# Weight-block sums for the seven-product matmuls staged in DRAM by accumulating DMAs, with `run_first`, `run` and `enter` rewired to load them

A Trainium2 kernel in Tile, reviewed for correctness before it was run.

## The reference

~~~python
import math
import jax, jax.numpy as jnp
from jax import lax
import numpy as np
D_MODEL = 1024
BATCH = 1
SEQ = 512
DEPTH = 2
N_MIXERS = 2
N_HEADS = 4
QK_DIM = D_MODEL // (2 * N_HEADS)
V_DIM = D_MODEL // N_HEADS
CHUNK = 128
GATE_CAP = 15.0
CONV_WIDTH = 3
D_FF = 4 * D_MODEL
EPS = 1e-6
N_MLSTM_LAYERS = (DEPTH + 1) // 2
N_CONV_LAYERS = DEPTH // 2
QK_COLS = N_HEADS * QK_DIM
MLSTM_IN = 2 * QK_COLS + 2 * D_MODEL + 2 * N_HEADS
CONV_IN = 3 * D_MODEL
kernel_name = "hybrid_mlstm_shortconv_sqrelu"
def rms_norm(x, g):
    xf = x.astype(jnp.float32)
    y = xf * lax.rsqrt(jnp.mean(xf * xf, axis=-1, keepdims=True) + EPS)
    return (y * g.astype(jnp.float32)).astype(x.dtype)
def mlstm_mixer(x, w_in, b_gates, g_hnorm, w_out):
    B_, S, _ = x.shape
    nc = S // CHUNK
    proj = x @ w_in
    q, k, v, o, gates = jnp.split(
        proj, [QK_COLS, 2 * QK_COLS, 2 * QK_COLS + D_MODEL, 2 * QK_COLS + 2 * D_MODEL], axis=-1)
    f32 = jnp.float32
    q = q.astype(f32).reshape(B_, S, N_HEADS, QK_DIM).transpose(0, 2, 1, 3)
    k = (k.astype(f32) * (QK_DIM ** -0.5)).reshape(B_, S, N_HEADS, QK_DIM).transpose(0, 2, 1, 3)
    v = v.astype(f32).reshape(B_, S, N_HEADS, V_DIM).transpose(0, 2, 1, 3)
    gates = gates.astype(f32) + b_gates.astype(f32)
    gates = GATE_CAP * jnp.tanh(gates / GATE_CAP)
    ig = gates[..., :N_HEADS].transpose(0, 2, 1)
    logf = jax.nn.log_sigmoid(gates[..., N_HEADS:]).transpose(0, 2, 1)
    qc = q.reshape(B_, N_HEADS, nc, CHUNK, QK_DIM)
    kc = k.reshape(B_, N_HEADS, nc, CHUNK, QK_DIM)
    vc = v.reshape(B_, N_HEADS, nc, CHUNK, V_DIM)
    igc = ig.reshape(B_, N_HEADS, nc, CHUNK)
    bcum = jnp.cumsum(logf.reshape(B_, N_HEADS, nc, CHUNK), axis=-1)
    b_last = bcum[..., -1]
    log_w = b_last[..., None] - bcum + igc
    m_loc = jnp.max(log_w, axis=-1)
    w = jnp.exp(log_w - m_loc[..., None])
    kv_loc = jnp.einsum('bhcl,bhcld,bhcle->bhcde', w, kc, vc)
    n_loc = jnp.einsum('bhcl,bhcld->bhcd', w, kc)
    def step(carry, inp):
        C, n, m = carry
        bl, ml, kvl, nl = inp
        m_new = jnp.maximum(bl + m, ml)
        a = jnp.exp(bl + m - m_new)
        s = jnp.exp(ml - m_new)
        C_new = a[..., None, None] * C + s[..., None, None] * kvl
        n_new = a[..., None] * n + s[..., None] * nl
        return (C_new, n_new, m_new), (C, n, m)
    init = (jnp.zeros((B_, N_HEADS, QK_DIM, V_DIM), f32),
            jnp.zeros((B_, N_HEADS, QK_DIM), f32),
            jnp.zeros((B_, N_HEADS), f32))
    xs = (jnp.moveaxis(b_last, 2, 0), jnp.moveaxis(m_loc, 2, 0),
          jnp.moveaxis(kv_loc, 2, 0), jnp.moveaxis(n_loc, 2, 0))
    _, (C_prev, n_prev, m_prev) = lax.scan(step, init, xs)
    C_prev = jnp.moveaxis(C_prev, 0, 2)
    n_prev = jnp.moveaxis(n_prev, 0, 2)
    m_prev = jnp.moveaxis(m_prev, 0, 2)
    causal = jnp.tril(jnp.ones((CHUNK, CHUNK), dtype=bool))
    logD = bcum[..., :, None] - bcum[..., None, :] + igc[..., None, :]
    logD = jnp.where(causal, logD, -jnp.inf)
    log_inter = bcum + m_prev[..., None]
    m_t = jnp.maximum(jnp.max(logD, axis=-1), log_inter)
    Dm = jnp.exp(logD - m_t[..., None])
    scores = jnp.einsum('bhcld,bhcsd->bhcls', qc, kc) * Dm
    inter = jnp.exp(log_inter - m_t)
    num = (jnp.einsum('bhcls,bhcse->bhcle', scores, vc)
           + inter[..., None] * jnp.einsum('bhcld,bhcde->bhcle', qc, C_prev))
    den = jnp.sum(scores, axis=-1) + inter * jnp.einsum('bhcld,bhcd->bhcl', qc, n_prev)
    h = num / jnp.maximum(jnp.abs(den), jnp.exp(-m_t))[..., None]
    h = h.reshape(B_, N_HEADS, S, V_DIM).transpose(0, 2, 1, 3)
    h = h * lax.rsqrt(jnp.mean(h * h, axis=-1, keepdims=True) + EPS)
    h = h * g_hnorm.astype(f32).reshape(N_HEADS, V_DIM)
    h = jax.nn.sigmoid(o.astype(f32)) * h.reshape(B_, S, D_MODEL)
    return h.astype(x.dtype) @ w_out
def short_conv_mixer(x, w_in, w_conv, w_out):
    proj = x @ w_in
    bgate, cgate, xh = jnp.split(proj, 3, axis=-1)
    u = cgate * xh
    conv = lax.conv_general_dilated(
        u, w_conv[:, None, :].astype(u.dtype), window_strides=(1,),
        padding=[(CONV_WIDTH - 1, 0)],
        dimension_numbers=('NWC', 'WIO', 'NWC'),
        feature_group_count=D_MODEL)
    return (bgate * conv) @ w_out
def sqrelu_mlp(x, w_up, w_down):
    h = jax.nn.relu(x @ w_up)
    return (h * h) @ w_down
def setup_inputs(seed: int = 0) -> dict:
    key = jax.random.key(seed)
    ks = jax.random.split(key, 12)
    f32 = jnp.float32
    x = jax.random.normal(ks[0], (BATCH, SEQ, D_MODEL), f32)
    norm_g = 1.0 + 0.05 * jax.random.normal(ks[1], (DEPTH, 4, D_MODEL), f32)
    w_in_mlstm = jax.random.normal(ks[2], (N_MLSTM_LAYERS, D_MODEL, MLSTM_IN), f32) * D_MODEL ** -0.5
    i_bias = -3.0 + 0.1 * jax.random.normal(ks[3], (N_MLSTM_LAYERS, N_HEADS), f32)
    f_bias = (jnp.linspace(3.0, 6.0, N_HEADS, dtype=f32)[None, :]
              + 0.1 * jax.random.normal(ks[4], (N_MLSTM_LAYERS, N_HEADS), f32))
    b_gates_mlstm = jnp.concatenate([i_bias, f_bias], axis=-1)
    g_hnorm = 1.0 + 0.05 * jax.random.normal(ks[5], (N_MLSTM_LAYERS, D_MODEL), f32)
    w_out_mlstm = jax.random.normal(ks[6], (N_MLSTM_LAYERS, D_MODEL, D_MODEL), f32) * D_MODEL ** -0.5
    w_in_conv = jax.random.normal(ks[7], (N_CONV_LAYERS, D_MODEL, CONV_IN), f32) * D_MODEL ** -0.5
    w_conv = jax.random.normal(ks[8], (N_CONV_LAYERS, CONV_WIDTH, D_MODEL), f32) * CONV_WIDTH ** -0.5
    w_out_conv = jax.random.normal(ks[9], (N_CONV_LAYERS, D_MODEL, D_MODEL), f32) * D_MODEL ** -0.5
    w_mlp_up = jax.random.normal(ks[10], (DEPTH, D_MODEL, D_FF), f32) * D_MODEL ** -0.5
    w_mlp_down = jax.random.normal(ks[11], (DEPTH, D_FF, D_MODEL), f32) * D_FF ** -0.5
    return {"x": x, "norm_g": norm_g, "w_in_mlstm": w_in_mlstm, "b_gates_mlstm": b_gates_mlstm,
            "g_hnorm": g_hnorm, "w_out_mlstm": w_out_mlstm, "w_in_conv": w_in_conv,
            "w_conv": w_conv, "w_out_conv": w_out_conv, "w_mlp_up": w_mlp_up,
            "w_mlp_down": w_mlp_down}
def reference(x, norm_g, w_in_mlstm, b_gates_mlstm, g_hnorm, w_out_mlstm, w_in_conv,
              w_conv, w_out_conv, w_mlp_up, w_mlp_down):
    for i in range(DEPTH):
        g = norm_g[i]
        j = i // N_MIXERS
        h = rms_norm(x, g[0])
        if i % N_MIXERS == 0:
            h = mlstm_mixer(h, w_in_mlstm[j], b_gates_mlstm[j], g_hnorm[j], w_out_mlstm[j])
        else:
            h = short_conv_mixer(h, w_in_conv[j], w_conv[j], w_out_conv[j])
        x = x + rms_norm(h, g[1])
        h = sqrelu_mlp(rms_norm(x, g[2]), w_mlp_up[i], w_mlp_down[i])
        x = x + rms_norm(h, g[3])
    return x
_drawn_inputs = setup_inputs
def setup_inputs(seed=0):
    import zlib
    import numpy as np
    out = dict(_drawn_inputs(seed))
    spreads = {}
    factors = {}
    for name, (base, spread) in spreads.items():
        noise = np.random.default_rng([zlib.crc32(name.encode()), seed]).standard_normal(out[name].shape)
        drawn = base * np.exp(spread * noise) if base else spread * noise
        out[name] = __import__('jax').numpy.asarray(drawn.astype(out[name].dtype))
    for name, factor in factors.items():
        out[name] = (out[name] * factor).astype(out[name].dtype)
    return out
~~~

## The kernel before

This version passed the check below.

~~~python
from contextlib import ExitStack
import concourse.bass as bass
import concourse.tile as tile
from concourse import mybir
from concourse.masks import make_identity
from concourse._compat import with_exitstack
F32 = mybir.dt.float32
F32R = mybir.dt.float32r
BF16 = mybir.dt.bfloat16
AF = mybir.ActivationFunctionType
ALU = mybir.AluOpType
P = 128
D = 1024
S = 512
NT = S // P
KO = D // P
H = 4
DK = 128
DV = 256
VA = DV + 1
QK = H * DK
FF = 4 * D
G = 4
CAP = 15.0
EPS = 1e-6
NU = 15
NHB = 4
NRAW = 7
NT2 = 8
LATE = 10.4
BLOCK = 5.2
PROD = 2.86
AHEAD = 3
@with_exitstack
def tile_hybrid_trunk(
    ctx: ExitStack,
    tc: tile.TileContext,
    x: bass.AP,
    norm_g: bass.AP,
    w_in_mlstm: bass.AP,
    b_gates: bass.AP,
    g_hnorm: bass.AP,
    w_out_mlstm: bass.AP,
    w_in_conv: bass.AP,
    w_conv: bass.AP,
    w_out_conv: bass.AP,
    w_up: bass.AP,
    w_dn: bass.AP,
    out: bass.AP,
):
    nc = tc.nc
    x2, out2 = x[0], out[0]
    const = ctx.enter_context(tc.tile_pool(name="const", bufs=1))
    big = ctx.enter_context(tc.tile_pool(name="big", bufs=1))
    ps = ctx.enter_context(tc.tile_pool(name="ps", bufs=1, space=bass.MemoryType.PSUM))
    dram = ctx.enter_context(tc.tile_pool(name="dram", bufs=1, space=bass.MemoryType.DRAM))
    def psum(tag, bufs):
        return ps.tile([P, 512], F32, tag=tag, name=tag, bufs=bufs)
    def pu():
        return psum("pu", 4)
    def pd():
        return psum("pd", 2)
    def pt():
        return psum("pt", 2)
    def half_kb(dtype=F32, n=512):
        return big.tile([P, n], dtype, tag="t2", name="t2", bufs=NT2)
    def split(dst_hi, dst_lo, src):
        hi = nc.scalar.copy(dst_hi, src)
        lo = nc.vector.tensor_tensor(
            out=dst_lo, in0=src, in1=dst_hi.bitcast(F32), op=ALU.subtract
        )
        return hi.ins, lo.ins
    def unit(shape, dtype=F32):
        return big.tile([P] + shape, dtype, tag="u", name="u", bufs=NU)
    def pair(dtype=F32R):
        return big.tile([P, 2, 2, 2, 256], dtype, tag="hb", name="hb", bufs=NHB)
    def raw_tile(shape, dtype=F32):
        return big.tile([P] + shape, dtype, tag="raw", name="raw", bufs=NRAW)
    def load(src, a):
        raw = raw_tile([1024])
        nc.sync.dma_start(raw.rearrange("p (a b) -> p a b", a=a), src)
        return raw
    def piece(src, a):
        return halved(load(src, a), a)
    def halved(raw, a):
        w = unit([2, 1024], F32R)
        split(w[:, 0, :], w[:, 1, :], raw)
        return w.rearrange("p s (a b) -> p s a b", a=a)
    def cols_piece(wm, c0):
        return piece(wm[:, c0 : c0 + P].rearrange("(ko p) m -> p ko m", p=P), KO)
    def mm3(o, lhs, rhs, first, last):
        lh, ll = lhs
        rh, rl = rhs
        nc.tensor.matmul(o, lh, rh, start=first, stop=False, skip_group_check=True)
        nc.tensor.matmul(o, lh, rl, start=False, stop=False, skip_group_check=True)
        nc.tensor.matmul(o, ll, rh, start=False, stop=last, skip_group_check=True)
    def rows_of(hT, k, t):
        c = (t % 2) * P
        return [hT[k // 2][:, i, t // 2, k % 2, c : c + P] for i in range(2)]
    def proj_T(o, w, xT, t0, t1):
        for ko in range(KO):
            if ko % 2 == 0:
                step(BLOCK * (t1 - t0) / NT / 4)
            mm3(
                o[:, t0 * P : t1 * P],
                (w[:, 0, ko, :], w[:, 1, ko, :]),
                [xT.f[i][ko // 4][:, ko % 4, t0 * P : t1 * P] for i in range(2)],
                ko == 0,
                ko == KO - 1,
            )
    queue = []
    def put_off(us, fn):
        queue.append([us, fn])
    def step(us):
        for item in queue:
            item[0] -= us
        while queue and queue[0][0] <= 0:
            queue.pop(0)[1]()
    def flush(n=0):
        while len(queue) > n:
            queue.pop(0)[1]()
    ident = const.tile([P, P], F32, name="ident")
    make_identity(nc, ident)
    mhalf = const.tile([P, 2], F32, name="mhalf")
    nc.vector.memset(mhalf, -0.5)
    def gain(i, k):
        g = const.tile([P, D], F32, tag="gain", name="gain", bufs=2)
        nc.gpsimd.dma_start(g, norm_g[i, k].partition_broadcast(P))
        return g
    def small(n=1):
        return const.tile([P, n], F32, tag="small", name="small", bufs=16)
    def rstd_of(ms, n=2):
        r = small()
        nc.vector.scalar_tensor_tensor(
            out=r, in0=ms[:, 0:1], scalar=EPS, in1=ms[:, 1:2], op0=ALU.add, op1=ALU.add
        )
        for i in range(2, n):
            nc.vector.tensor_tensor(out=r, in0=r, in1=ms[:, i : i + 1], op=ALU.add)
        nc.gpsimd.tensor_tensor(out=r, in0=r, in1=mhalf[:, 0:1], op=ALU.pow)
        return r
    def junk(n):
        return big.tile([P, n], BF16, tag="junk", name="junk", bufs=1)
    def part_ms(src, ms, i):
        n = src.shape[-1]
        nc.scalar.activation(
            junk(n), src, AF.Square, scale=float(D) ** -0.5, accum_out=ms[:, i : i + 1]
        )
    class Plain:
        def __init__(self):
            self.f = [[unit([4, S], F32R) for _ in range(2)] for _ in range(2)]
        def take(self, t, q, tp):
            c = slice(t * P, (t + 1) * P)
            return split(
                self.f[0][q][:, :, c], self.f[1][q][:, :, c], tp.rearrange("p (k n) -> p k n", k=4)
            )
    class Seven:
        def __init__(self):
            self.f = {}
            self.keep = [None, None]
            self.first = None
        def part(self, name, c, src):
            if name not in self.f:
                self.f[name] = unit([2, 4, 256], F32R)
            f = self.f[name]
            split(f[:, 0, :, c], f[:, 1, :, c], src)
        def take(self, t, q, tp):
            c = slice((t % 2) * P, (t % 2 + 1) * P)
            a = tp.rearrange("p (k n) -> p k n", k=4)
            if t < 2:
                if t == 0:
                    self.keep[q] = raw_tile([4, 256])
                self.part(("a11", "a12")[q], c, a)
                nc.scalar.copy(self.keep[q][:, :, c], a)
                return
            if q == 0:
                self.first = a
                return
            tt = nc.vector.tensor_tensor
            k0, k1 = (k[:, :, c] for k in self.keep)
            def temp():
                return half_kb().rearrange("p (k n) -> p k n", k=4)
            p1, r3 = temp(), temp()
            self.part("a22", c, a)
            nc.scalar.copy(p1, a)
            tt(out=p1, in0=self.first, in1=p1, op=ALU.subtract)
            tt(out=r3, in0=self.first, in1=k0, op=ALU.subtract)
            self.part("p1", c, p1)
            tt(out=k0, in0=k0, in1=p1, op=ALU.subtract)
            self.part("n2", c, k0)
            self.part("r3", c, r3)
            tt(out=k1, in0=k1, in1=k0, op=ALU.subtract)
            self.part("p4", c, k1)
    def halves(n=2):
        return [slice(i * D // n, (i + 1) * D // n) for i in range(n)]
    def pre_norm(t, xt, g, xT, late):
        ms = small(2)
        for hf, hs in enumerate(halves()):
            part_ms(xt[:, hs], ms, hf)
        r = rstd_of(ms)
        xns = []
        for hs, gh in zip(halves(), g if isinstance(g, list) else [g[:, hs] for hs in halves()]):
            xn = half_kb()
            ins = nc.vector.scalar_tensor_tensor(
                out=xn, in0=xt[:, hs], scalar=r, in1=gh, op0=ALU.mult, op1=ALU.mult
            )
            xns.append(xn)
        def turn():
            for q, xn in enumerate(xns):
                tp = pt()
                for k in range(4):
                    nc.tensor.transpose(
                        tp[:, k * P : (k + 1) * P], xn[:, k * P : (k + 1) * P], ident
                    )
                last = xT.take(t, q, tp)
            return last
        if late is None:
            return ins.ins, turn
        put_off(late, turn)
    def add_normed(yg, ms, xt, store):
        r = rstd_of(ms, len(yg))
        for hs, y in yg:
            nc.vector.scalar_tensor_tensor(
                out=xt[:, hs], in0=y, scalar=r, in1=xt[:, hs], op0=ALU.mult, op1=ALU.add
            )
            if store is not None:
                nc.sync.dma_start(store[:, hs], xt[:, hs])
    def last_product(wm, r0, hT, g, tail, accs=None, ends=False, ahead=None):
        flush()
        ws = {}
        parts = [halves() for _ in range(NT)]
        if ends:
            parts[NT - 1] = halves()[:1] + halves(4)[2:]
        ygs = [[] for _ in range(NT)]
        mss = [None] * NT
        def ks(o, t, cs, k0, k1):
            hf, c0 = divmod(cs.start, 512)
            n = cs.stop - cs.start
            for k in range(k0, k1):
                w = ws[hf][k // 2]
                mm3(
                    o[:, 0:n],
                    rows_of(hT, k, t),
                    (w[:, 0, k % 2, c0 : c0 + n], w[:, 1, k % 2, c0 : c0 + n]),
                    k == 0,
                    k == KO - 1,
                )
        def done(o, t, cs):
            n = cs.stop - cs.start
            step(BLOCK * n / 512)
            i = len(ygs[t])
            if i == 0:
                mss[t] = small(len(parts[t]))
            yg = half_kb(n=n) if accs is None else accs[t][:, cs]
            ygs[t].append((cs, yg))
            last = i == len(parts[t]) - 1
            o = o[:, 0:n]
            if accs is None:
                part_ms(o, mss[t], i)
                nc.vector.tensor_tensor(out=yg, in0=o, in1=g[:, cs], op=ALU.mult)
            else:
                y = accs[t][:, cs]
                nc.vector.tensor_tensor(out=y, in0=y, in1=o, op=ALU.add)
                part_ms(y, mss[t], i)
                eng = nc.vector if ends and t == NT - 1 else nc.gpsimd
                eng.tensor_tensor(out=yg, in0=y, in1=g[:, cs], op=ALU.mult)
            if last:
                tail(t, ygs[t], mss[t])
        for hf in range(2):
            ws[hf] = [
                piece(
                    wm[r0 + 2 * i * P : r0 + 2 * (i + 1) * P, halves()[hf]].rearrange(
                        "(k p) m -> p k m", p=P
                    ),
                    2,
                )
                for i in range(4)
            ]
            os = [pd() for _ in range(2)]
            first = KO - 2 if hf == 0 else 0
            for t in range(2):
                ks(os[t], t, parts[t][hf], 0, first)
            for t in range(2):
                ks(os[t], t, parts[t][hf], first, KO)
                done(os[t], t, parts[t][hf])
        for t in range(2, NT):
            if ahead is not None:
                ahead()
            for cs in parts[t]:
                o = pd()
                ks(o, t, cs, 0, KO)
                done(o, t, cs)
    wi = w_in_mlstm[0]
    xT = Plain()
    def token_tiles():
        ts = [unit([2, D]) for _ in range(NT // 2)]
        return [ts[t // 2][:, t % 2, :] for t in range(NT)]
    xs = token_tiles()
    def load_x(t):
        nc.sync.dma_start(xs[t], x2[t * P : (t + 1) * P, :])
    v = [None] * NT
    def v_src(hf, i):
        c0 = 2 * QK + hf * 512
        return wi[2 * i * P : 2 * (i + 1) * P, c0 : c0 + 512].rearrange("(k p) m -> p k m", p=P)
    def v_half(hf, ws, before, after):
        for t in range(NT):
            before(t)
            o = pu()
            for ko in range(KO):
                if ko % 2 == 0:
                    step(BLOCK / 4)
                mm3(
                    o,
                    [xT.f[i][ko // 4][:, ko % 4, t * P : (t + 1) * P] for i in range(2)],
                    (ws[ko // 2][:, 0, ko % 2, :], ws[ko // 2][:, 1, ko % 2, :]),
                    ko == 0,
                    ko == KO - 1,
                )
            if hf == 0:
                if t % 2 == 0:
                    v[t : t + 2] = [unit([2, H, VA])] * 2
                v[t] = v[t][:, t % 2]
                nc.gpsimd.memset(v[t][:, :, DV : DV + 1], 1.0)
            nc.scalar.copy(
                v[t][:, 2 * hf : 2 * hf + 2, 0:DV], o.rearrange("p (h e) -> p h e", h=2)
            )
            after(t)
    grow = const.tile([1, D], F32, tag="gain", name="grow", bufs=2)
    nc.sync.dma_start(grow, norm_g[0, 0].rearrange("(one n) -> one n", one=1))
    for hs in halves():
        nc.sync.dma_start(xs[0][:, hs], x2[0:P, hs])
    raws = [load(v_src(0, i), 2) for i in range(2)]
    load_x(1)
    raws += [load(v_src(0, i), 2) for i in range(2, 4)]
    ones = const.tile([1, P], F32, name="ones")
    nc.vector.memset(ones, 1.0)
    g0 = const.tile([P, D], F32, tag="gain", name="gain", bufs=2)
    gps = [pu() for _ in range(2)]
    for hs, o in zip(halves(), gps):
        nc.tensor.matmul(o, ones, grow[:, hs], start=True, stop=True)
    normed, turn = pre_norm(0, xs[0], gps, xT, None)
    with tc.issue_after(normed):
        ws = [halved(raws[0], 2)]
    hi, lo = turn()
    def next_x(t):
        if t + 1 < NT:
            if t > 0:
                load_x(t + 1)
            pre_norm(t + 1, xs[t + 1], g0, xT, 2.6)
    with tc.issue_after(hi), tc.issue_after(lo):
        ws.append(halved(raws[1], 2))
        for hs, o in zip(halves(), gps):
            nc.scalar.copy(g0[:, hs], o)
        next_x(0)
        ws += [halved(raw, 2) for raw in raws[2:]]
    v_half(0, ws, lambda t: next_x(t) if t > 0 else None, lambda t: None)
    graw = raw_tile([KO, 2 * H])
    later = tc.keep_in_program_order
    later(
        nc.sync.dma_start(
            graw,
            wi[:, 2 * QK + 2 * D : 2 * QK + 2 * D + 2 * H].rearrange("(ko p) m -> p ko m", p=P),
        )
    )
    gw = raw_tile([KO, P], F32R)
    nc.gpsimd.memset(gw.bitcast(F32), 0.0)
    for e in range(2):
        split(
            gw[:, :, 32 * e : 32 * e + H],
            gw[:, :, 64 + 32 * e : 64 + 32 * e + H],
            graw[:, :, e * H : (e + 1) * H],
        )
    bg = const.tile([P, 1], F32, name="bg")
    nc.gpsimd.memset(bg, 0.0)
    bcol = b_gates[0].rearrange("(n one) -> n one", one=1)
    later(nc.sync.dma_start(bg[0:H, :], bcol[0:H]))
    later(nc.sync.dma_start(bg[32 : 32 + H, :], bcol[H : 2 * H]))
    bgc = const.tile([P, 1], F32, name="bgc")
    later(
        nc.vector.tensor_scalar(out=bgc, in0=bg, scalar1=1.0 / CAP, scalar2=None, op0=ALU.mult)
    )
    qT = [None] * H
    kT = [None] * H
    qk = [None] * H
    gp = pd()
    for ko in range(KO):
        for part in range(2):
            nc.tensor.matmul(
                gp,
                gw[:, ko, :],
                xT.f[part][ko // 4][:, ko % 4, :],
                start=ko == 0 and part == 0,
                stop=ko == KO - 1 and part == 1,
            )
    def take_qk(i, o):
        h = i // 2
        if i % 2 == 0:
            if h % 2 == 0:
                qk[h : h + 2] = [pair(F32).rearrange("p a b c n -> p a (b c n)")] * 2
            qk[h] = qk[h][:, h % 2, :].rearrange("p (a n) -> p a n", a=2)
            nc.scalar.mul(qk[h][:, 1, :], o, float(DK) ** -0.5)
            kT[h] = qk[h][:, 1, :]
        else:
            nc.vector.tensor_copy(qk[h][:, 0, :], o)
            qT[h] = qk[h][:, 0, :]
    qkw = []
    def qk_blocks(i0, i1):
        for i in range(i0, i1):
            while len(qkw) < min(2 * H, i + 3):
                h, q = len(qkw) // 2, len(qkw) % 2
                qkw.append(cols_piece(wi, (0 if q else QK) + h * DK))
            o = pu()
            proj_T(o, qkw[i], xT, 0, NT)
            take_qk(i, o)
    qk_blocks(0, 1)
    row_tiles = [unit([4, S]) for _ in range(2)]
    row_i = [0]
    def rows():
        i = row_i[0]
        row_i[0] += 1
        return row_tiles[i // 4][0:H, i % 4, :]
    GR = 32 + H
    glow, th = half_kb()[0:GR, :], half_kb()[0:GR, :]
    nc.vector.tensor_copy(glow, gp[64 : 64 + GR, :])
    nc.vector.tensor_tensor(out=glow, in0=gp[0:GR, :], in1=glow, op=ALU.add)
    nc.scalar.activation(th, glow, AF.Tanh, bias=bgc[0:GR], scale=1.0 / CAP)
    thi, thf = th[0:H, :], th[32:GR, :]
    e, u, lnu, nb = rows(), rows(), rows(), rows()
    nc.scalar.activation(e, thf, AF.Exp, scale=-CAP)
    nc.vector.tensor_scalar(out=u, in0=e, scalar1=1.0, scalar2=None, op0=ALU.add)
    nc.scalar.activation(lnu, u, AF.Ln)
    nc.vector.tensor_scalar(out=u, in0=u, scalar1=1.0, scalar2=None, op0=ALU.subtract)
    nc.vector.reciprocal(u, u)
    nc.vector.tensor_tensor(out=e, in0=e, in1=u, op=ALU.mult)
    nc.vector.tensor_tensor(out=lnu, in0=lnu, in1=e, op=ALU.mult)
    reset = rows()
    nc.gpsimd.memset(reset, 1.0)
    nc.gpsimd.memset(reset.rearrange("h (c l) -> h c l", l=P)[:, :, 0:1], 0.0)
    nc.vector.tensor_tensor_scan(nb, reset, lnu, 0.0, op0=ALU.mult, op1=ALU.add)
    T1 = half_kb()
    nc.gpsimd.memset(T1, 0.0)
    a = T1[0:H, :]
    nc.vector.scalar_tensor_tensor(
        out=a, in0=thi, scalar=CAP, in1=nb, op0=ALU.mult, op1=ALU.add
    )
    M = rows()
    mprev = const.tile([H, NT + 1], F32, name="mprev")
    nc.gpsimd.memset(mprev, 0.0)
    for c in range(NT):
        cs = slice(c * P, (c + 1) * P)
        nc.vector.tensor_tensor_scan(
            M[:, cs], a[:, cs], a[:, cs], mprev[:, c : c + 1], op0=ALU.max, op1=ALU.max
        )
        last = slice((c + 1) * P - 1, (c + 1) * P)
        nc.vector.tensor_tensor(
            out=mprev[:, c + 1 : c + 2], in0=M[:, last], in1=nb[:, last], op=ALU.subtract
        )
    def by_chunk(r):
        return r.rearrange("h (c l) -> h c l", l=P)
    M3 = by_chunk(M)
    nc.vector.tensor_tensor(
        out=by_chunk(T1[32 : 32 + H, :]),
        in0=mprev[:, 0:NT].unsqueeze(2).broadcast_to([H, NT, P]),
        in1=M3,
        op=ALU.subtract,
    )
    nc.vector.tensor_tensor(out=T1[64 : 64 + H, :], in0=nb, in1=M, op=ALU.subtract)
    nc.vector.tensor_tensor(
        out=by_chunk(T1[96 : 96 + H, :]),
        in0=by_chunk(a),
        in1=M3[:, :, P - 1 : P].broadcast_to([H, NT, P]),
        op=ALU.subtract,
    )
    qk_blocks(1, 4)
    cps = pt()
    for c in range(NT):
        nc.tensor.transpose(cps[:, c * P : (c + 1) * P], T1[:, c * P : (c + 1) * P], ident)
    cp4 = cps.rearrange("p (c q m) -> p c q m", c=NT, q=4)
    acol = const.tile([P, NT, H], F32, name="acol")
    nc.scalar.copy(acol, cp4[:, :, 0, 0:H])
    ecol = const.tile([P, NT, 3, H], F32, name="ecol")
    nc.scalar.activation(ecol, cp4[:, :, 1:4, 0:H], AF.Exp)
    qk_blocks(4, 5)
    lastp = half_kb(n=P)
    nc.gpsimd.tensor_copy(lastp, ident[:, P - 1 : P].to_broadcast([P, P]))
    dps = pt()
    nc.tensor.matmul(dps[:, 0 : NT * H], lastp, ecol[:, :, 0, :], start=True, stop=True)
    dec = const.tile([P, NT, H], F32, name="dec")
    nc.vector.tensor_copy(dec.rearrange("p c h -> p (c h)"), dps[:, 0 : NT * H])
    M2 = big.tile([P, S], F32R, tag="t2", name="M2", bufs=NT2)[0:GR, :]
    nc.gpsimd.memset(M2.bitcast(F32), 0.0)
    split(M2[0:H, :], M2[32:GR, :], M)
    sel = big.tile([P, H, P], F32R, tag="t2", name="sel", bufs=NT2)[0:GR, :, :]
    nc.gpsimd.memset(sel.bitcast(F32), 0.0)
    for h in range(H):
        for p0 in (0, 32):
            nc.vector.tensor_copy(
                sel[p0 : p0 + H, h, :],
                ident[p0 : p0 + H, p0 + h : p0 + h + 1].to_broadcast([H, P]),
            )
    DT = pair(F32).rearrange("p a b c (d l) -> p (a b) (c d) l", l=P)
    for h in range(H):
        if h == 2:
            qk_blocks(5, 6)
        mb = pt()
        nc.tensor.matmul(mb, sel[:, h, :], M2, start=True, stop=True)
        for c in range(NT):
            nc.scalar.activation(
                DT[:, h, c, :],
                mb[:, c * P : (c + 1) * P],
                AF.Exp,
                bias=acol[:, c, h : h + 1],
                scale=-1.0,
            )
        nc.gpsimd.affine_select(
            out=DT[:, h, :, :],
            in_=DT[:, h, :, :],
            compare_op=ALU.is_ge,
            fill=0.0,
            base=0,
            pattern=[[0, NT], [1, P]],
            channel_multiplier=-1,
        )
    qk_blocks(6, 8)
    comb = [None] * NT
    Pm = [None] * NT
    kw = [None] * NT
    C = [None] * H
    Cs = unit([2, H, VA])
    def chunk_of(ts, c):
        if c % 2 == 0:
            ts[c : c + 2] = [raw_tile([2, S])] * 2
        ts[c] = ts[c][:, c % 2, :]
        return ts[c].rearrange("p (h l) -> p h l", h=H)
    def scores(c):
        cs = slice(c * P, (c + 1) * P)
        sp = pd()
        for h in range(H):
            nc.tensor.matmul(
                sp[:, h * P : (h + 1) * P], kT[h][:, cs], qT[h][:, cs], start=True, stop=True
            )
        nc.vector.tensor_tensor(
            out=chunk_of(Pm, c),
            in0=sp.rearrange("p (h l) -> p h l", h=H),
            in1=DT[:, :, c, :],
            op=ALU.mult,
        )
        if c < NT - 1:
            kp = pd()
            for h in range(H):
                nc.tensor.transpose(kp[:, h * P : (h + 1) * P], kT[h][:, cs], ident)
            nc.vector.tensor_tensor(
                out=chunk_of(kw, c),
                in0=kp.rearrange("p (h l) -> p h l", h=H),
                in1=ecol[:, c, 2, :].unsqueeze(2).broadcast_to([P, H, P]),
                op=ALU.mult,
            )
    def core(c, hf):
        cs = slice(c * P, (c + 1) * P)
        if hf == 0:
            if c % 2 == 0:
                comb[c : c + 2] = [unit([2, H, VA])] * 2
            comb[c] = comb[c][:, c % 2]
        for h in range(2 * hf, 2 * hf + 2):
            ip = pt()
            nc.tensor.matmul(
                ip[:, 0:VA], Pm[c][:, h * P : (h + 1) * P], v[c][:, h, :], start=True, stop=True
            )
            if c == 0:
                nc.scalar.copy(comb[c][:, h, :], ip[:, 0:VA])
            else:
                ep = pd()
                nc.tensor.matmul(ep[:, 0:VA], qT[h][:, cs], C[h], start=True, stop=True)
                nc.scalar.mul(comb[c][:, h, :], ep[:, 0:VA], ecol[:, c, 0, h : h + 1])
                nc.vector.tensor_tensor(
                    out=comb[c][:, h, :], in0=comb[c][:, h, :], in1=ip[:, 0:VA], op=ALU.add
                )
            if c < NT - 1:
                vp = pd()
                nc.tensor.matmul(
                    vp[:, 0:VA], kw[c][:, h * P : (h + 1) * P], v[c][:, h, :], start=True, stop=True
                )
                Cn = Cs[:, c % 2, h, :]
                if c == 0:
                    nc.vector.tensor_copy(Cn, vp[:, 0:VA])
                else:
                    nc.vector.scalar_tensor_tensor(
                        out=Cn,
                        in0=C[h],
                        scalar=dec[:, c, h : h + 1],
                        in1=vp[:, 0:VA],
                        op0=ALU.mult,
                        op1=ALU.add,
                    )
                C[h] = Cn
        hs = slice(2 * hf, 2 * hf + 2)
        r = small(2)
        den = comb[c][:, hs, DV:VA].rearrange("p h one -> p (h one)")
        nc.vector.scalar_tensor_tensor(
            out=r, in0=den, scalar=-1.0, in1=ecol[:, c, 1, hs], op0=ALU.mult, op1=ALU.max
        )
        nc.vector.tensor_tensor(out=r, in0=r, in1=den, op=ALU.max)
        nc.vector.reciprocal(r, r)
        ms = small(2)
        for i in range(2):
            nc.scalar.activation(
                junk(DV), comb[c][:, 2 * hf + i, 0:DV], AF.Square, scale=float(DV) ** -0.5,
                accum_out=ms[:, i : i + 1],
            )
        f = small(2)
        nc.vector.tensor_tensor(out=f, in0=r, in1=r, op=ALU.mult)
        nc.vector.tensor_tensor(out=f, in0=f, in1=ms, op=ALU.mult)
        nc.vector.tensor_scalar(out=f, in0=f, scalar1=EPS, scalar2=None, op0=ALU.add)
        nc.gpsimd.tensor_tensor(out=f, in0=f, in1=mhalf, op=ALU.pow)
        nc.vector.tensor_tensor(out=f, in0=f, in1=r, op=ALU.mult)
        for i in range(2):
            hh = comb[c][:, 2 * hf + i, 0:DV]
            nc.vector.tensor_scalar(
                out=hh, in0=hh, scalar1=f[:, i : i + 1], scalar2=None, op0=ALU.mult
            )
    vrow = half_kb(n=P)[0:32, :]
    nc.sync.dma_start(vrow[0:24, :], w_conv[0].rearrange("k (j p) -> (k j) p", p=P))
    nc.sync.dma_start(vrow[24:32, :], g_hnorm[0].rearrange("(j p) -> j p", p=P))
    vps = pt()
    nc.tensor.transpose(vps[:, 0:32], vrow, ident[0:32, 0:32])
    vcol = const.tile([P, 32], F32, name="vcol")
    nc.vector.tensor_copy(vcol, vps[:, 0:32])
    hT = [None] * (KO // 2)
    def put_pair(ts, j, src):
        if j % 2 == 0:
            ts[j // 2] = pair()
        f = ts[j // 2]
        split(f[:, 0, :, j % 2, :], f[:, 1, :, j % 2, :], src.rearrange("p (a n) -> p a n", a=2))
    def take_o(j, o, late):
        sg = half_kb()
        nc.scalar.activation(sg, o, AF.Sigmoid)
        put_off(late, lambda: gated(j, sg))
    def gated(j, sg):
        h, e0 = j // 2, (j % 2) * P
        tp = pt()
        for c in range(NT):
            nc.tensor.transpose(tp[:, c * P : (c + 1) * P], comb[c][:, h, e0 : e0 + P], ident)
        pr = half_kb()
        nc.vector.scalar_tensor_tensor(
            out=pr, in0=tp, scalar=vcol[:, 24 + j : 25 + j], in1=sg, op0=ALU.mult, op1=ALU.mult
        )
        put_pair(hT, j, pr)
    def scores_and_core(t):
        scores(t)
        if t > 0:
            core(t - 1, 0)
    v_half(1, [piece(v_src(1, i), 2) for i in range(4)], lambda t: None, scores_and_core)
    for j in range(KO):
        w = cols_piece(wi, 2 * QK + D + j * P)
        o = pu()
        proj_T(o, w, xT, 0, NT)
        take_o(j, o, BLOCK if j < KO - 1 else 0)
        if j <= NT:
            core((j - 1) % NT, 0 if j == 0 else 1)
    xs = token_tiles()
    xd = [dram.tile([P, D], F32, name=f"xd{t}") for t in range(NT)]
    def fetch_x():
        xs[:] = token_tiles()
        for t in range(NT):
            nc.gpsimd.dma_start(xs[t], xd[t])
    def tail_to(gn, nxt):
        def tail(t, yg, ms2):
            if nxt is None:
                add_normed(yg, ms2, xs[t], out2[t * P : (t + 1) * P, :])
            else:
                add_normed(yg, ms2, xs[t], None)
                pre_norm(t, xs[t], gn, nxt, LATE)
                nc.gpsimd.dma_start(xd[t], xs[t])
        return tail
    for t in range(NT):
        load_x(t)
    xT2 = Seven()
    def prod(o, fw, fx, first):
        for p in range(4):
            step(PROD / 4)
            for u in range(2):
                mm3(
                    o[:, u * 256 : (u + 1) * 256],
                    [fw[:, i, p, u * P : (u + 1) * P] for i in range(2)],
                    [fx[:, i, p, :] for i in range(2)],
                    first and p == 0 and u == 0,
                    p == 3,
                )
    class Quad:
        def __init__(self, wm, c0, c1, xT, take, claim=lambda: None):
            self.wm, self.cols, self.xT, self.take = wm, (c0, c1), xT, take
            self.claim = claim
        def block(self, kh, nh):
            c = self.cols[nh]
            raw = raw_tile([4, 256])
            nc.sync.dma_start(
                raw,
                self.wm[kh * 512 : (kh + 1) * 512, c : c + 256].rearrange("(p q) m -> q p m", q=P),
            )
            return raw
        def factor(self, src):
            w = unit([2, 4, 256], F32R)
            split(w[:, 0], w[:, 1], src)
            return w
        def values(self):
            return by_tile(half_kb())
        def prepare(self):
            self.f1 = self.factor(self.block(0, 0))
        def prepare_more(self):
            self.f2 = self.factor(self.block(1, 0))
        def begin(self, bank):
            self.x, self.y = bank(), pu()
            prod(self.x, self.f1, self.xT.f["a11"], True)
            nc.scalar.mul(by_tile(self.y), by_tile(self.x), -1.0)
        def second(self):
            prod(self.x, self.f2, self.xT.f["a12"], False)
        def put_by(self):
            self.v = self.values()
            nc.scalar.copy(self.v, by_tile(self.x))
        def sums(self):
            tt = nc.vector.tensor_tensor
            a, b = self.block(0, 0), self.block(0, 1)
            tt(out=a, in0=a, in1=b, op=ALU.add)
            d = self.block(1, 1)
            t2 = raw_tile([4, 256])
            tt(out=t2, in0=a, in1=d, op=ALU.add)
            tt(out=b, in0=b, in1=d, op=ALU.add)
            c = self.block(1, 0)
            tt(out=c, in0=c, in1=t2, op=ALU.add)
            self.ts = c, a, t2, b, d
        def run_first(self):
            tt = nc.vector.tensor_tensor
            f = self.xT.f
            self.claim()
            o, z, y = pd(), pd(), self.y
            f4, f5, f6, f7, f3 = (self.factor(t) for t in self.ts)
            prod(o, f4, f["a22"], True)
            prod(z, f5, f["p1"], True)
            s5 = self.values()
            nc.scalar.copy(s5, by_tile(z))
            prod(y, f6, f["n2"], False)
            s2 = self.values()
            nc.scalar.copy(s2, by_tile(y))
            prod(z, f3, f["p4"], False)
            prod(y, f7, f["r3"], False)
            tt(out=s2, in0=by_tile(z), in1=s2, op=ALU.add)
            self.take(1, 0, s2, None)
            s3 = self.values()
            nc.scalar.mul(s3, by_tile(y), -1.0)
            tt(out=s5, in0=by_tile(y), in1=s5, op=ALU.add)
            self.take(1, 1, s5, None)
            self.take(0, 0, self.v, None)
            tt(out=s3, in0=by_tile(o), in1=s3, op=ALU.add)
            self.take(0, 1, s3, None)
        def run(self, begun):
            tt = nc.vector.tensor_tensor
            f = self.xT.f
            bank = pd if begun else pu
            self.claim()
            a, b = self.block(0, 0), self.block(0, 1)
            if not begun:
                self.f1 = self.factor(a)
                self.begin(pu)
            y = self.y
            tt(out=a, in0=a, in1=b, op=ALU.add)
            f5 = self.factor(a)
            z = bank()
            if not begun:
                prod(z, f5, f["p1"], True)
            d = self.block(1, 1)
            tt(out=a, in0=a, in1=d, op=ALU.add)
            f6 = self.factor(a)
            prod(y, f6, f["n2"], False)
            s5, s2 = self.values(), self.values()
            if begun:
                nc.scalar.copy(s2, by_tile(y))
                prod(z, f5, f["p1"], True)
            nc.scalar.copy(s5, by_tile(z))
            if not begun:
                nc.scalar.copy(s2, by_tile(y))
            c = self.block(1, 0)
            if not begun:
                self.f2 = self.factor(c)
                self.second()
                self.take(0, 0, self.values(), by_tile(self.x))
            tt(out=b, in0=b, in1=d, op=ALU.add)
            prod(y, self.factor(b), f["r3"], False)
            o = bank()
            nc.scalar.mul(by_tile(o), by_tile(y), -1.0)
            prod(z, self.factor(d), f["p4"], False)
            tt(out=s5, in0=by_tile(y), in1=s5, op=ALU.add)
            self.take(1, 1, s5, None)
            tt(out=s2, in0=by_tile(z), in1=s2, op=ALU.add)
            self.take(1, 0, s2, None)
            if begun:
                self.take(0, 0, self.v, None)
            tt(out=a, in0=a, in1=c, op=ALU.add)
            prod(o, self.factor(a), f["a22"], False)
            self.take(0, 1, self.values(), by_tile(o))
    def enter(quads):
        for qd in quads:
            qd.prepare()
        yield
        for qd in quads:
            qd.prepare_more()
        quads[0].sums()
        yield
        flush(2)
        for qd, bank in zip(quads, (pd, pd, pu)):
            qd.begin(bank)
        for qd in quads:
            qd.second()
            qd.put_by()
        flush()
    def by_tile(o):
        return o.rearrange("p (u n) -> p u n", u=2)
    def mlp(i, xT, gain_of, tail_of, ends=False, ahead=None):
        NG = FF // P // G
        hs = [None] * (FF // P // 2)
        def quad(g):
            def take(nh, half, c, o):
                j = 2 * g + nh
                if o is not None:
                    nc.scalar.activation(c, o, AF.Relu)
                else:
                    o = c
                nc.vector.scalar_tensor_tensor(
                    out=c, in0=o, scalar=0.0, in1=c, op0=ALU.max, op1=ALU.mult
                )
                if hs[j] is None:
                    hs[j] = pair()
                split(hs[j][:, 0, half], hs[j][:, 1, half], c)
            return Quad(w_up[i], g * 512, g * 512 + 256, xT, take)
        ys = []
        def down(g):
            if g == 0:
                ys.extend(token_tiles())
            for hf, cs in enumerate(halves()):
                ws = [
                    piece(
                        w_dn[i][r * P : (r + 2) * P, cs].rearrange("(k p) m -> p k m", p=P), 2
                    )
                    for r in (g * G, g * G + 2)
                ]
                for t in range(NT):
                    o = pd()
                    for k in range(G):
                        w = ws[k // 2]
                        mm3(
                            o,
                            rows_of(hs, g * G + k, t),
                            (w[:, 0, k % 2, :], w[:, 1, k % 2, :]),
                            k == 0,
                            k == G - 1,
                        )
                    yh = ys[t][:, cs]
                    if g == 0:
                        nc.scalar.copy(yh, o)
                    else:
                        nc.vector.tensor_tensor(out=yh, in0=yh, in1=o, op=ALU.add)
        quads = [quad(g) for g in range(NG)]
        yield from enter(quads[:AHEAD])
        gy, tail = gain_of(), tail_of()
        quads[0].run_first()
        quads[1].run(True)
        for g in range(NG - 2):
            down(g)
            quads[g + 2].run(g + 2 < AHEAD)
            if g == NG - 4:
                fetch_x()
        last_product(w_dn[i], FF - D, hs[-(KO // 2) :], gy, tail, ys, ends, ahead)
    def conv(xT, gain_of, tail_of, ahead):
        wm = w_in_conv[0]
        yT = [None] * (KO // 2)
        ys = {}
        tt = nc.vector.tensor_tensor
        def gated(p):
            u = raw_tile([2, S])
            uh = u.rearrange("p u (h n) -> p h u n", h=2)
            got = {}
            def claim():
                if p % 2 == 0:
                    ys[0] = unit([4, S])
                    nc.gpsimd.memset(ys[0][:, 0, 0:1], 0.0)
                nc.gpsimd.memset(u[:, 0, 0:1], 0.0)
            def take(nh, half, v, o):
                if (nh, half) == (0, 0) and o is not None:
                    nc.scalar.copy(v, o)
                    o = None
                got[nh, half] = v if o is None else o
                if (0, half) in got and (1, half) in got:
                    tt(out=uh[:, half], in0=got[0, half], in1=got[1, half], op=ALU.mult)
                if len(got) < 4:
                    return
                for i in range(2):
                    j = 2 * p + i
                    y = ys[0][:, j % 4, :]
                    nc.scalar.mul(y, u[:, i, :], vcol[:, 16 + j : 17 + j])
                    for k in (1, 0):
                        n = 2 - k
                        nc.vector.scalar_tensor_tensor(
                            out=y[:, n:],
                            in0=u[:, i, : S - n],
                            scalar=vcol[:, 8 * k + j : 8 * k + j + 1],
                            in1=y[:, n:],
                            op0=ALU.mult,
                            op1=ALU.add,
                        )
            return Quad(wm, D + p * 256, 2 * D + p * 256, xT, take, claim)
        def out_gate(b):
            def take(nh, half, v, o):
                j = 2 * b + nh
                y = ys[0].rearrange("p u (h n) -> p h u n", h=2)[:, half, 2 * nh : 2 * nh + 2, :]
                tt(out=v, in0=v if o is None else o, in1=y, op=ALU.mult)
                if yT[j] is None:
                    yT[j] = pair()
                split(yT[j][:, 0, half], yT[j][:, 1, half], v)
            return Quad(wm, b * 512, b * 512 + 256, xT, take)
        quads = [gated(0), gated(1), gated(2), out_gate(0), gated(3), out_gate(1)]
        first = quads[:AHEAD]
        yield from enter(first)
        quads[0].run_first()
        for i in (1, 3, 2, 4, 5):
            quads[i].run(quads[i] in first)
            if i == 2:
                fetch_x()
        last_product(w_out_conv[0], 0, yT, gain_of(), tail_of(), ahead=ahead)
    xT3, xT4 = Seven(), Seven()
    m0 = mlp(
        0, xT2, lambda: gain(0, 3), lambda: tail_to(gain(1, 0), xT3), ahead=lambda: next(sc)
    )
    sc = conv(xT3, lambda: gain(1, 1), lambda: tail_to(gain(1, 2), xT4), lambda: next(m1))
    m1 = mlp(1, xT4, lambda: gain(1, 3), lambda: tail_to(None, None), ends=True)
    last_product(
        w_out_mlstm[0], 0, hT, gain(0, 1), tail_to(gain(0, 2), xT2), ahead=lambda: next(m0)
    )
    for m in (m0, sc, m1):
        for _ in m:
            pass
_INS = [
    "x", "norm_g", "w_in_mlstm", "b_gates_mlstm", "g_hnorm", "w_out_mlstm", "w_in_conv",
    "w_conv", "w_out_conv", "w_mlp_up", "w_mlp_down",
]
_OUTS = [((1, 512, 1024), "float32")]
def kernel(**inputs):
    import numpy as _np
    import concourse.bacc as _bacc
    import concourse.tile as _tile
    from concourse import mybir as _mybir
    from concourse.bass_utils import run_bass_kernel_spmd as _run
    nc = _bacc.Bacc("TRN2", target_bir_lowering=False, num_devices=1)
    arrays, args = {}, []
    for name in _INS:
        a = _np.ascontiguousarray(inputs[name])
        arrays[f"in_{name}_dram"] = a
        args.append(nc.dram_tensor(f"in_{name}_dram", a.shape, _mybir.dt.from_np(a.dtype), kind="ExternalInput").ap())
    for i, (shape, dtype) in enumerate(_OUTS):
        dt = _mybir.dt.from_np(_np.dtype(dtype))
        args.append(nc.dram_tensor(f"out_{i}_dram", shape, dt, kind="ExternalOutput").ap())
    with _tile.TileContext(nc) as tc:
        tile_hybrid_trunk(tc, *args)
    r = _run(nc, [arrays], core_ids=[0])
    got = tuple(r.results[0][f"out_{i}_dram"] for i in range(len(_OUTS)))
    return got[0]
~~~

## The change

The seven-product (Winograd-style) projections need sums of weight blocks, which the vector engine formed in SBUF just before each product. The change has DMA form them ahead of time. A `Sums` object copies four weight blocks into DRAM tiles, and staged GpSimd DMAs with `accum_op=ALU.add` turn these into a+b, a+b+d, b+d and a+b+c+d. `Quad` then loads each finished sum with `summed(i)`, which takes adds off the vector engine and frees the raw tiles that `sums()` held.

~~~diff
--- before.py
+++ after.py
@@ -288,8 +288,29 @@
             for cs in parts[t]:
                 o = pd()
                 ks(o, t, cs, 0, KO)
                 done(o, t, cs)
+    class Sums:
+        def __init__(self, wm, c0, c1):
+            def src(kh, c):
+                return wm[kh * 512 : (kh + 1) * 512, c : c + 256].rearrange("(p q) m -> q p m", q=P)
+            self.a, self.b, self.c, self.d = src(0, c0), src(0, c1), src(1, c0), src(1, c1)
+            self.f = [
+                dram.tile([P, 4, 256], F32, name=f"f{n}_{len(made)}") for n in (5, 6, 7, 3)
+            ]
+        def stage(self, i):
+            f5, f6, f7, f3 = self.f
+            if i == 0:
+                for f, blk in zip(self.f, (self.a, self.d, self.b, self.c)):
+                    nc.sync.dma_start(f, blk)
+                return
+            for f, blk in (((f5, self.b), (f7, self.d)), ((f6, f5),), ((f3, f6),))[i - 1]:
+                nc.gpsimd.dma_start(f, blk, accum_op=ALU.add)
+    made = {}
+    def sums_of(key, wm, cols):
+        for c in cols:
+            made[key, c[0]] = Sums(wm, *c)
+        return [made[key, c[0]] for c in cols]
     wi = w_in_mlstm[0]
     xT = Plain()
     def token_tiles():
         ts = [unit([2, D]) for _ in range(NT // 2)]
@@ -643,9 +664,25 @@
         nc.vector.scalar_tensor_tensor(
             out=pr, in0=tp, scalar=vcol[:, 24 + j : 25 + j], in1=sg, op0=ALU.mult, op1=ALU.mult
         )
         put_pair(hT, j, pr)
+    def up_cols(gs):
+        return [(g * 512, g * 512 + 256) for g in gs]
+    early = sums_of(0, w_up[0], up_cols(range(AHEAD)))
+    later = sums_of(
+        "conv",
+        w_in_conv[0],
+        [(D + p * 256, 2 * D + p * 256) for p in range(3)]
+        + up_cols([0])
+        + [(D + 768, 2 * D + 768)]
+        + up_cols([1]),
+    ) + sums_of(1, w_up[1], up_cols(range(AHEAD)))
+    def all_of(sums, i):
+        for sm in sums:
+            sm.stage(i)
     def scores_and_core(t):
+        if t != 2:
+            all_of(early, min(t, 2))
         scores(t)
         if t > 0:
             core(t - 1, 0)
     v_half(1, [piece(v_src(1, i), 2) for i in range(4)], lambda t: None, scores_and_core)
@@ -653,8 +690,10 @@
         w = cols_piece(wi, 2 * QK + D + j * P)
         o = pu()
         proj_T(o, w, xT, 0, NT)
         take_o(j, o, BLOCK if j < KO - 1 else 0)
+        if j == 3:
+            all_of(early, 3)
         if j <= NT:
             core((j - 1) % NT, 0 if j == 0 else 1)
     xs = token_tiles()
     xd = [dram.tile([P, D], F32, name=f"xd{t}") for t in range(NT)]
@@ -685,11 +724,12 @@
                     first and p == 0 and u == 0,
                     p == 3,
                 )
     class Quad:
-        def __init__(self, wm, c0, c1, xT, take, claim=lambda: None):
+        def __init__(self, wm, c0, c1, xT, take, key, claim=lambda: None):
             self.wm, self.cols, self.xT, self.take = wm, (c0, c1), xT, take
             self.claim = claim
+            self.pre = made.get((key, c0))
         def block(self, kh, nh):
             c = self.cols[nh]
             raw = raw_tile([4, 256])
             nc.sync.dma_start(
@@ -715,26 +755,19 @@
             prod(self.x, self.f2, self.xT.f["a12"], False)
         def put_by(self):
             self.v = self.values()
             nc.scalar.copy(self.v, by_tile(self.x))
-        def sums(self):
-            tt = nc.vector.tensor_tensor
-            a, b = self.block(0, 0), self.block(0, 1)
-            tt(out=a, in0=a, in1=b, op=ALU.add)
-            d = self.block(1, 1)
-            t2 = raw_tile([4, 256])
-            tt(out=t2, in0=a, in1=d, op=ALU.add)
-            tt(out=b, in0=b, in1=d, op=ALU.add)
-            c = self.block(1, 0)
-            tt(out=c, in0=c, in1=t2, op=ALU.add)
-            self.ts = c, a, t2, b, d
+        def summed(self, i):
+            raw = raw_tile([4, 256])
+            nc.sync.dma_start(raw, self.pre.f[i])
+            return self.factor(raw)
         def run_first(self):
             tt = nc.vector.tensor_tensor
             f = self.xT.f
             self.claim()
             o, z, y = pd(), pd(), self.y
-            f4, f5, f6, f7, f3 = (self.factor(t) for t in self.ts)
-            prod(o, f4, f["a22"], True)
+            prod(o, self.factor(self.block(1, 1)), f["a22"], True)
+            f5, f6, f7, f3 = (self.summed(i) for i in range(4))
             prod(z, f5, f["p1"], True)
             s5 = self.values()
             nc.scalar.copy(s5, by_tile(z))
             prod(y, f6, f["n2"], False)
@@ -754,56 +787,62 @@
         def run(self, begun):
             tt = nc.vector.tensor_tensor
             f = self.xT.f
             bank = pd if begun else pu
+            pre = self.pre is not None
             self.claim()
-            a, b = self.block(0, 0), self.block(0, 1)
+            if not pre:
+                a, b = self.block(0, 0), self.block(0, 1)
             if not begun:
-                self.f1 = self.factor(a)
+                self.f1 = self.factor(self.block(0, 0) if pre else a)
                 self.begin(pu)
             y = self.y
-            tt(out=a, in0=a, in1=b, op=ALU.add)
-            f5 = self.factor(a)
+            if not pre:
+                tt(out=a, in0=a, in1=b, op=ALU.add)
+            f5 = self.summed(0) if pre else self.factor(a)
             z = bank()
             if not begun:
                 prod(z, f5, f["p1"], True)
-            d = self.block(1, 1)
-            tt(out=a, in0=a, in1=d, op=ALU.add)
-            f6 = self.factor(a)
+            if not pre:
+                d = self.block(1, 1)
+                tt(out=a, in0=a, in1=d, op=ALU.add)
+            f6 = self.summed(1) if pre else self.factor(a)
             prod(y, f6, f["n2"], False)
             s5, s2 = self.values(), self.values()
             if begun:
                 nc.scalar.copy(s2, by_tile(y))
                 prod(z, f5, f["p1"], True)
             nc.scalar.copy(s5, by_tile(z))
             if not begun:
                 nc.scalar.copy(s2, by_tile(y))
-            c = self.block(1, 0)
+            if not pre or not begun:
+                c = self.block(1, 0)
             if not begun:
                 self.f2 = self.factor(c)
                 self.second()
                 self.take(0, 0, self.values(), by_tile(self.x))
-            tt(out=b, in0=b, in1=d, op=ALU.add)
-            prod(y, self.factor(b), f["r3"], False)
+            if not pre:
+                tt(out=b, in0=b, in1=d, op=ALU.add)
+            prod(y, self.summed(2) if pre else self.factor(b), f["r3"], False)
             o = bank()
             nc.scalar.mul(by_tile(o), by_tile(y), -1.0)
-            prod(z, self.factor(d), f["p4"], False)
+            prod(z, self.factor(self.block(1, 1) if pre else d), f["p4"], False)
             tt(out=s5, in0=by_tile(y), in1=s5, op=ALU.add)
             self.take(1, 1, s5, None)
             tt(out=s2, in0=by_tile(z), in1=s2, op=ALU.add)
             self.take(1, 0, s2, None)
             if begun:
                 self.take(0, 0, self.v, None)
-            tt(out=a, in0=a, in1=c, op=ALU.add)
-            prod(o, self.factor(a), f["a22"], False)
+            if not pre:
+                tt(out=a, in0=a, in1=c, op=ALU.add)
+            prod(o, self.summed(3) if pre else self.factor(a), f["a22"], False)
             self.take(0, 1, self.values(), by_tile(o))
     def enter(quads):
         for qd in quads:
             qd.prepare()
         yield
         for qd in quads:
             qd.prepare_more()
-        quads[0].sums()
         yield
         flush(2)
         for qd, bank in zip(quads, (pd, pd, pu)):
             qd.begin(bank)
@@ -828,9 +867,9 @@
                 )
                 if hs[j] is None:
                     hs[j] = pair()
                 split(hs[j][:, 0, half], hs[j][:, 1, half], c)
-            return Quad(w_up[i], g * 512, g * 512 + 256, xT, take)
+            return Quad(w_up[i], g * 512, g * 512 + 256, xT, take, i)
         ys = []
         def down(g):
             if g == 0:
                 ys.extend(token_tiles())
@@ -862,8 +901,12 @@
         gy, tail = gain_of(), tail_of()
         quads[0].run_first()
         quads[1].run(True)
         for g in range(NG - 2):
+            if i == 0:
+                for k in range(3):
+                    if 0 <= g - k < 4:
+                        all_of(later[3 * k : 3 * k + 3], g - k)
             down(g)
             quads[g + 2].run(g + 2 < AHEAD)
             if g == NG - 4:
                 fetch_x()
@@ -904,18 +947,18 @@
                             in1=y[:, n:],
                             op0=ALU.mult,
                             op1=ALU.add,
                         )
-            return Quad(wm, D + p * 256, 2 * D + p * 256, xT, take, claim)
+            return Quad(wm, D + p * 256, 2 * D + p * 256, xT, take, "conv", claim)
         def out_gate(b):
             def take(nh, half, v, o):
                 j = 2 * b + nh
                 y = ys[0].rearrange("p u (h n) -> p h u n", h=2)[:, half, 2 * nh : 2 * nh + 2, :]
                 tt(out=v, in0=v if o is None else o, in1=y, op=ALU.mult)
                 if yT[j] is None:
                     yT[j] = pair()
                 split(yT[j][:, 0, half], yT[j][:, 1, half], v)
-            return Quad(wm, b * 512, b * 512 + 256, xT, take)
+            return Quad(wm, b * 512, b * 512 + 256, xT, take, "conv")
         quads = [gated(0), gated(1), gated(2), out_gate(0), gated(3), out_gate(1)]
         first = quads[:AHEAD]
         yield from enter(first)
         quads[0].run_first()
~~~

## The check

The check is the build for the chip, then a run in the instruction-level simulator with its race detector on. The run must end, and the outputs must be finite and agree with the reference within bounds. The ways it can end:

A. it passes
B. a data race: two accesses to the same memory (SBUF, PSUM or DRAM) that nothing orders, a PSUM bank conflict among them
C. a semaphore race: a wait that different increments can meet, or an increment or clear that is not ordered with a wait and can change what the wait sees
D. deadlock or hang: instructions wait on each other for ever, whether the build finds the cycle, the simulator stops, or the run times out
E. NaN or inf turns up in an output or on the way
F. wrong values: finite, but they differ from the reference by more than the check allows
G. a read of memory that was never written or still holds another tile's data, or an access out of bounds
H. the build refuses the kernel: no space, an operand or instruction that the hardware rules do not allow, or a check of the builder such as low-precision accumulation
I. the chip stops the program with an error

## The review, before the run

Notation: a, b, c, d are blocks (0,0), (0,1), (1,0), (1,1) of a Quad's weights. A11 to A22 are the activation blocks.

**What the DRAM tiles hold.** Stage 0 zips `self.f` = f5, f6, f7, f3 with a, d, b, c. Later stages add b to f5 and d to f7, then f5 to f6, then f6 to f3. The results are f5 = a+b, f6 = a+b+d, f7 = b+d and f3 = a+b+c+d. The tile called f3 is therefore the total of all four blocks.

**Pairing in `run`.** `summed(3)` goes with `f["a22"]` and `self.block(1, 1)` goes with `f["p4"]`. This matches the old code.

**Pairing in `run_first`: the least trusted place.**
- The old code had `self.ts = c, a, t2, b, d`, unpacked as `f4, f5, f6, f7, f3`. There f4 was the total, used with a22, and f3 was plain d, used with p4.
- The new code has `prod(o, self.factor(self.block(1, 1)), f["a22"], True)`, so a22 now multiplies d.
- It then unpacks `f5, f6, f7, f3 = (self.summed(i) for i in range(4))`. The unchanged line `prod(z, f3, f["p4"], False)` therefore multiplies p4 by the total. The two weights have changed places.

Algebra, with p1 = A21−A22, n2 = A11−A21+A22, p4 = A12−n2:
- `s2` before p4 is A11·b + (A11−A21+A22)·d. Adding p4·d gives A11·b + A12·d, the correct C12. The new code is off by p4·(a+b+c).
- `s3` should be −y + A22·(a+b+c+d) = A21·a + A22·c, the correct C21. With A22·d it becomes A21·a − A22·a − A22·b.

C11 and C22 use neither factor and stay right. Both wrong blocks reach `take(1, 0, …)` and `take(0, 1, …)`.

`run_first` serves `quads[0]` in MLP 0, the conv and MLP 1, so every stage is hit. With unit activations and weight variance 1/1024, the wrong C12 has about six times the correct variance. After squared ReLU its power is about 36 times. 256 such columns of 4096 outweigh the rest for tokens 0–255. Everything stays finite, and an error of this size is no rounding matter.

**DRAM ordering.** Each f tile is a pool tile, so Tile orders the stage 0 write, the accumulate and the `summed` read, as it already does for `xd`. Stage 2 reads f5 after stage 1. Safe.

**Stage coverage.** `early` runs stage 0 at t=0, 1 at t=1, 2 at t=3 and 3 at j=3, all before MLP 0. For `later`, NG−2 = 6, and g−k covers 0..3 for each k in 0..2. Nine Sums finish by g=5, before the conv's first `summed`. No unwritten read.

**Names and keys.** There are twelve distinct keys, and `len(made)` is taken before insertion, so tile names are unique. Rebinding `later` comes after its last call as `keep_in_program_order`. `Quad` lookups match: `("conv", D + p*256)`, `("conv", 0)`, `("conv", 512)`, `(0|1, g*512)`. Groups 3 and up get `None` and take the old path.

**Accumulating DMA.** It is fp32 to fp32, issued from GpSimd. The Trainium skill's DMA page ties accumulation to that software path. Shapes agree at [128, 4, 256]. A builder refusal of DRAM-to-DRAM accumulate is a small residual risk.

**Slots.** `run_first` still makes five `u` factors in the same order of use. Raw tiles are now short-lived, where `sums()` held five, so NRAW=7 is under less pressure. PSUM banks are unchanged. No new wait cycle: the staging DMAs wait only on other DMAs.

**Undefined names in `run`.** With `pre`, a, b and d are unused, and `c` is used only when `not begun`, where it is loaded.

Chances: A 3%, B 2%, C 0.5%, D 1.5%, E 0.5%, F 88%, G 1%, H 3%, I 0.5%.

Forecast: F.

## The result

The version gave wrong values.

~~~text
output 0 (1, 512, 1024): relative error 6.402e-01 (under 2e-2 is asked for); farthest at (0, 77, 877): -2.5187323093414307 for 6.113796234130859
~~~

## The repair

A later version passed the same check. Against the failing version:

~~~diff
--- before.py
+++ after.py
@@ -304,7 +304,7 @@
                     nc.sync.dma_start(f, blk)
                 return
             for f, blk in (((f5, self.b), (f7, self.d)), ((f6, f5),), ((f3, f6),))[i - 1]:
-                nc.gpsimd.dma_start(f, blk, accum_op=ALU.add)
+                nc.gpsimd.dma_start(f, blk, accum_op=ALU.add, max_dma_last_dim=D)
     made = {}
     def sums_of(key, wm, cols):
         for c in cols:
@@ -765,8 +765,9 @@
             f = self.xT.f
             self.claim()
             o, z, y = pd(), pd(), self.y
-            prod(o, self.factor(self.block(1, 1)), f["a22"], True)
-            f5, f6, f7, f3 = (self.summed(i) for i in range(4))
+            f4, f5, f6, f7 = (self.summed(i) for i in (3, 0, 1, 2))
+            f3 = self.factor(self.block(1, 1))
+            prod(o, f4, f["a22"], True)
             prod(z, f5, f["p1"], True)
             s5 = self.values()
             nc.scalar.copy(s5, by_tile(z))
~~~

## Which parts matter

Each of these was run through the same check:

- only the part of the repair at lines 307 to 307 (from `nc.gpsimd.dma_start(f, blk, accum_op=ALU.add)`) of the failing version: gave wrong values, as before
- only the part of the repair at lines 768 to 769 (from `prod(o, self.factor(self.block(1, 1)), f["a22"], True)`) of the failing version: passed the check

## Why

**The fault.** The new `Sums` class gives the name f3 to a different matrix from the one `run_first` calls f3. Write a, b, c, d for the weight blocks (0,0), (0,1), (1,0), (1,1). In `Sums`, stage 0 copies a, d, b, c into f5, f6, f7, f3. The later stages turn these into f5 = a+b, f6 = a+b+d, f7 = b+d and f3 = a+b+c+d.

In the old `run_first`, `self.ts = c, a, t2, b, d` was unpacked as `f4, f5, f6, f7, f3`. There f4 was the total a+b+c+d, multiplied with a22, and f3 was plain d, multiplied with p4.

The failing version writes `prod(o, self.factor(self.block(1, 1)), f["a22"], True)` and `f5, f6, f7, f3 = (self.summed(i) for i in range(4))`. The unchanged line `prod(z, f3, f["p4"], False)` then takes the total. So a22 meets d and p4 meets the total: the two weights are exchanged.

**The arithmetic.** From `Seven.take`, p1 = A21−A22, n2 = A11−A21+A22, r3 = A21−A11 and p4 = A12−n2.
- `s2` should end as A11·b + A12·d. It ends with p4·(a+b+c) added.
- `s3` should end as A21·a + A22·c. It ends as A21·a − A22·a − A22·b.
- The results A11·a + A12·c and A21·b + A22·d use neither exchanged product and stay right.

`run_first` is called for `quads[0]` in MLP 0, in the conv and in MLP 1. In each, one 256-column block is wrong for tokens 0–255 and another for tokens 256–511. Through p4, which holds A21 and A22, a token t below 256 also picks up activations of token t+256.

The values stay finite, so nothing shows before the comparison. A relative error of 6.402e-01 is far beyond rounding against a bound of 2e-2. The farthest element is at token 77, in the half that carries p4·(a+b+c), the larger of the two errors. That fits, but one position proves little.

**The repair.** The lines that matter are these:
- `f4, f5, f6, f7 = (self.summed(i) for i in (3, 0, 1, 2))`
- `f3 = self.factor(self.block(1, 1))`
- `prod(o, f4, f["a22"], True)`

They give a22 the total and p4 the block d, as in the old `run_first` and as in `run`, where `summed(3)` already goes with `f["a22"]`. The products then add up to the right blocks, so this is a cure and not a silenced check. Applied alone, this part passed the check.

The other part adds `max_dma_last_dim=D` to the accumulating DMA. Alone it still gave wrong values, and the check passes without it, so it has nothing to do with this fault. The run without it shows that the staged sums as first written were good enough in the simulator: with the plain `accum_op=ALU.add` line, the kernel passed with the race detector on.

**Not settled.** No run separates the shares of the three stages in the error, and the figure 0.64 is not derived here. What `max_dma_last_dim=D` was meant to change is not shown by any run.

## On a chip

Yes, the exchange would give the same kind of finite wrong answer on a chip and raises no error of its own, because the matmuls are told to multiply the wrong pairs. This rests on the kernel's code; no ordering or checker rule is involved. No run here was on a chip, so whether the accumulating DMAs as first written also work there is not shown.

## The review in hindsight

The review was right in both the letter and the cause. The step that decided it was to work out what each DRAM tile holds after all stages, remarking that "The tile called f3 is therefore the total of all four blocks", and then to check the pairing separately in `run` and in `run_first`. The first agreed with the old code and the second did not.

Expanding `s2` and `s3` then showed that the exchange does not cancel. The power estimate gave good reason to expect that the error would not hide under the bound. The review also left the accumulating DMAs with only a small chance of failure, and the partial run with that line unchanged bears this out for the build and the simulator.

One loose phrase: "so every stage is hit" covers only the three stages built from `Quad`. The mLSTM mixer uses `Plain` and is untouched.

## What to carry to other kernels

When precomputed factors move into a new holder, write down what each stored name contains at the end and compare it with what every consumer means by the same name. Check each consumer by itself: here `run` paired the factors correctly while `run_first` did not. For a scheme with fewer products than the plain blocked multiply, expand every output block symbolically after the change, since an exchange of factors of equal shape can leave shapes, counts and ordering intact and show only as wrong values.
